# A change to a kernel

A Trainium2 kernel in raw Bass. Each change is traced through the code before it is run; then its result is given, and at the end why.

## The inputs

From the reference program:

~~~python
D_MODEL = 1024
BATCH = 1
SEQ = 2048
DEPTH = 1
DEC_BATCH = 1
DEC_SEQ = 512
PAST_LEN = 128
N_MIXERS = 4
D_FF = 4 * D_MODEL
EPS = 1e-6
POOL_WINDOWS = (2, 4, 8, 16)
N_POOL_GROUPS = len(POOL_WINDOWS)
POOL_GROUP = D_MODEL // N_POOL_GROUPS
CONV_WIDTH = 31
SGU_WIDTH = D_MODEL
SGU_HEADS = 4
SGU_HEAD_DIM = SGU_WIDTH // SGU_HEADS
SGU_CHUNK = 128
FNET_GROUPS = 4
FNET_GROUP = D_MODEL // FNET_GROUPS
N_POOL_LAYERS = (DEPTH - 0 + N_MIXERS - 1) // N_MIXERS
N_CONV_LAYERS = (DEPTH - 1 + N_MIXERS - 1) // N_MIXERS
N_SGU_LAYERS = (DEPTH - 2 + N_MIXERS - 1) // N_MIXERS
N_FNET_LAYERS = (DEPTH - 3 + N_MIXERS - 1) // N_MIXERS
kernel_name = "interleaved_pool_conv_sgu_fourier_encoder"
_drawn_inputs = setup_inputs
def setup_inputs(seed: int = 0) -> dict:
    key = jax.random.key(seed)
    ks = jax.random.split(key, 32)
    D = D_MODEL
    def nrm(k, shape, scale):
        return jax.random.normal(k, shape, jnp.float32) * scale
    def gain(k, shape):
        return 1.0 + 0.05 * jax.random.normal(k, shape, jnp.float32)
    return {
        "x_prompt": nrm(ks[0], (BATCH, SEQ, D), 1.0),
        "x_sample": nrm(ks[1], (DEC_BATCH, DEC_SEQ, D), 1.0),
        "norm_mix_g": gain(ks[2], (DEPTH, D)),
        "norm_mlp_g": gain(ks[3], (DEPTH, D)),
        "w_up": nrm(ks[4], (DEPTH, D, D_FF), D ** -0.5),
        "w_down": nrm(ks[5], (DEPTH, D_FF, D), D_FF ** -0.5),
        "final_norm_g": gain(ks[6], (D,)),
        "pool_w": nrm(ks[7], (N_POOL_LAYERS, N_POOL_GROUPS, POOL_GROUP, POOL_GROUP), POOL_GROUP ** -0.5),
        "pool_scale": gain(ks[8], (N_POOL_LAYERS, D)),
        "conv_w_in": nrm(ks[9], (N_CONV_LAYERS, D, 2 * D), D ** -0.5),
        "conv_b_in": nrm(ks[10], (N_CONV_LAYERS, 2 * D), 0.02),
        "conv_dw": nrm(ks[11], (N_CONV_LAYERS, CONV_WIDTH, D), CONV_WIDTH ** -0.5),
        "conv_dw_b": nrm(ks[12], (N_CONV_LAYERS, D), 0.02),
        "conv_ln_g": gain(ks[13], (N_CONV_LAYERS, D)),
        "conv_ln_b": nrm(ks[14], (N_CONV_LAYERS, D), 0.02),
        "conv_w_out": nrm(ks[15], (N_CONV_LAYERS, D, D), D ** -0.5),
        "conv_b_out": nrm(ks[16], (N_CONV_LAYERS, D), 0.02),
        "sgu_w_in": nrm(ks[17], (N_SGU_LAYERS, D, 2 * SGU_WIDTH), D ** -0.5),
        "sgu_b_in": nrm(ks[18], (N_SGU_LAYERS, 2 * SGU_WIDTH), 0.02),
        "sgu_ln_g": gain(ks[19], (N_SGU_LAYERS, SGU_WIDTH)),
        "sgu_ln_b": nrm(ks[20], (N_SGU_LAYERS, SGU_WIDTH), 0.02),
        "sgu_ws": nrm(ks[21], (N_SGU_LAYERS, SGU_HEADS, SGU_CHUNK, SGU_CHUNK), SGU_CHUNK ** -0.5),
        "sgu_bs": gain(ks[22], (N_SGU_LAYERS, SGU_HEADS, SGU_CHUNK)),
        "sgu_w_out": nrm(ks[23], (N_SGU_LAYERS, SGU_WIDTH, D), SGU_WIDTH ** -0.5),
        "sgu_b_out": nrm(ks[24], (N_SGU_LAYERS, D), 0.02),
        "fnet_w_out": nrm(ks[25], (N_FNET_LAYERS, D, D), D ** -0.5),
        "fnet_b_out": nrm(ks[26], (N_FNET_LAYERS, D), 0.02),
    }
def setup_inputs(seed=0):
    import zlib
    import numpy as np
    out = dict(_drawn_inputs(seed))
    spreads = {}
    factors = {}
    for name, (base, spread) in spreads.items():
        noise = np.random.default_rng([zlib.crc32(name.encode()), seed]).standard_normal(out[name].shape)
        drawn = base * np.exp(spread * noise) if base else spread * noise
        out[name] = __import__('jax').numpy.asarray(drawn.astype(out[name].dtype))
    for name, factor in factors.items():
        out[name] = (out[name] * factor).astype(out[name].dtype)
    return out
~~~

## The kernel

This version passes the check below. Parts that the changes do not touch are left out, as marked.

~~~python
from contextlib import ExitStack
import concourse.bass as bass
from concourse import mybir
from concourse.alu_op_type import AluOpType as ALU
P = 128
D = 1024
F = 4096
GT = 512
GROUPS = 5
EPS = 1e-6
WINDOWS = 4
WC = D // WINDOWS
CT = WC // P
HALO = 8
HT = GT + 2 * HALO
NORMS = GT // P + 1
DT = D // P
TT = GT // P
HALF = 512
NH = D // HALF
RING = 4
SPREADS = TT + 1
FP = 4
PAIRS = F // (FP * P)
STEPS = GROUPS * PAIRS
UPS = STEPS * FP
FT = 2
P1, P5, P6, P3, P7, P2, P4 = range(7)
OPENS = (P1, P5, P2)
TAKES = {P1: (0, 0), P5: (1, 1), P6: (0, 1), P3: (0, 1), P7: (1, 1), P2: (0, 0), P4: (1, 0)}
FIRSTS = (P1, P5, P6, P4)
# ... lines 32 to 38 stand in the diff
CUTS = [P - HALO + i * INNER for i in range(TT)]
OUT_AT = [0] + CUTS
OUT_N = [b - a for a, b in zip(OUT_AT, CUTS + [GT])]
ROW_AT = [0] + [c - HALO for c in CUTS]
ROW_N = [min(P, GT + HALO - at) for at in ROW_AT]
TILES = len(OUT_AT)
BAND = OUT_N[0]
TILE_ORDER = (0, 1, 4, 2, 3)
ACT_TILES = (0, 1, 4)
DVE_TILES = (2, 3)
LAST = GROUPS - 1
SLOTS = D // WC
WARM_UP = (20, 18)
BETWEEN = {0: 18, 1: 20}
FIRST = 0
FIRST_OUTS = WINDOWS * TT
STATS_STEP = 2
WINDOW_STEP = 3
MIXED_STEP = 7
SUM_STEPS = [sum(v + 2 for v in range(w)) for w in range(WINDOWS + 1)]
def is_boundary(n):
    return n > 0 and n % PAIRS == 0
def ring_turns():
    turns, at = {}, 0
    for n in range(STEPS + 1):
        for k in range(NP if n > 0 else 0):
            turns[NP * (n - 1) + k] = at
            at += 1
# ... lines 67 to 73 stand in the diff
    return q - W_SLOTS - W_MORE if q >= CACHED + W_MORE else None
def build(nc, x, halos, x_turned, w_up, w_down, pool_w, pool_scale, g_mix, g_mlp, g_fin, ends, bands, ident_in,
          w_cache, pw_cache, out):
    f32 = mybir.dt.float32
    f32r = mybir.dt.float32r
    ACT = mybir.ActivationFunctionType
    pool_w_v = pool_w.rearrange("g (t p) e -> p (g t) e", p=P)
    ctx = ExitStack()
    with ctx:
        def sb(name, shape, dt=f32):
            return ctx.enter_context(nc.sbuf_tensor(name, shape, dt))
        def pb(name, shape):
            return ctx.enter_context(nc.psum_tensor(name, shape, f32))
        def sem(name):
            return ctx.enter_context(nc.semaphore(name))
        with ExitStack() as rooms:
            def room(name, shape, dt=f32):
                return rooms.enter_context(nc.sbuf_tensor(name, shape, dt))
            first_x = room("first_x", [P, TILES, D])
            band = room("band", [P, 2, WINDOWS, BAND])
            band_x = room("band_x", [P, TILES, WINDOWS, BAND])
        h2_hi = sb("h2_hi", [P, DT, GT], f32r)
        h2_lo = sb("h2_lo", [P, DT, GT], f32r)
        a_slot = sb("a_slot", [P, A_SLOTS, 2, 2, GT // 2], f32r)
        with ExitStack() as rooms:
            pw_hi = rooms.enter_context(nc.sbuf_tensor("pw_hi", [P, WINDOWS * CT, WC], f32r))
            pw_lo = rooms.enter_context(nc.sbuf_tensor("pw_lo", [P, WINDOWS * CT, WC], f32r))
        with ExitStack() as rooms:
            w_more = rooms.enter_context(nc.sbuf_tensor("w_more", [P, W_MORE, 2, 2, HALF], f32r))
        wd_raw = sb("wd_raw", [P, FP, D])
        with ExitStack() as rooms:
            x1n = rooms.enter_context(nc.sbuf_tensor("x1n", [P, TT, D], f32))
        sums = [sb(f"sums{i}", [P, CT, HT]) for i in range(2)]
        dt_hi = sb("dt_hi", [P, CT, GT], f32r)
        dt_lo = sb("dt_lo", [P, CT, GT], f32r)
        w_slot = sb("w_slot", [P, W_SLOTS, 2, 2, HALF], f32r)
        wu_raw = sb("wu_raw", [P, FT, DT, P])
# ... lines 111 to 116 stand in the diff
        halo_room = sb("halo_room", [P, D])
        xt = sb("xt", [P, 2, CT, HT])
        rs_b = sb("rs_b", [P, HT])
        end_scale = sb("end_scale", [P, WINDOWS, CT, 2, HALO])
        pw_slot = sb("pw_slot", [P, 2, CT, WC], f32r)
        with ExitStack() as rooms:
            t_sum = rooms.enter_context(nc.sbuf_tensor("t_sum", [P, 2, HALF], f32))
        g_fin_b = sb("g_fin_b", [P, NH, HALF])
        g_mix_c = sb("g_mix_c", [P, DT])
        g_mlp_c = sb("g_mlp_c", [P, DT])
        ident = sb("ident", [P, P])
        power = sb("power", [P, NORMS])
        eps = sb("eps", [P, NORMS])
        warm = sb("warm", [P, 1])
        warm_square = sb("warm_square", [P, 1])
        ms_x = sb("ms_x", [P, NORMS])
        me_x = sb("me_x", [P, NORMS])
        rs_x = sb("rs_x", [P, NORMS])
        ms_m = sb("ms_m", [P, TT])
        ms_part = sb("ms_part", [P, WINDOWS, TT])
        me_m = sb("me_m", [P, TT])
        rs_m = sb("rs_m", [P, TT])
        ms_f = sb("ms_f", [P, TT])
        me_f = sb("me_f", [P, TT])
        rs_f = sb("rs_f", [P, TT])
        xh = halo_room[0:2 * HALO, :]
        rs_diag = halo_room[:, 0:GT + 2 * HALO]
        ones = halo_room[:, D - P:D]
        junk = dt_hi[:, :, :].rearrange("p c t -> p (c t)")
        c_flat = c_acc[:, :, :, :].rearrange("p k j e -> p (k j e)")
        pw_raw = c_flat[:, 0:2 * D].rearrange("p (q e) -> p q e", e=WC)
        scale_b = c_flat[:, 2 * D:3 * D]
        first_squares = c_flat[:, 3 * D:4 * D]
        row_squares = [a_raw[:, i // 2, 2 * (i % 2):2 * (i % 2) + 2, :].rearrange("p f t -> p (f t)")
                       for i in range(TT)] + [junk]
        first_dt = [(dt_hi[:, :, :], dt_lo[:, :, :])] + [(w_slot[:, i, 0, :, :], w_slot[:, i, 1, :, :])
                                                       for i in range(WINDOWS - 1)]
        up_ps = pb("up_ps", [P, FT, HALF])
        ring_ps = pb("ring_ps", [P, RING, HALF])
        mix_ps = pb("mix_ps", [P, 2, HALF])
        first_banks = [mix_ps[:, :, :], up_ps[:, :, :], ring_ps[:, 0:2, :], ring_ps[:, 2:4, :]]
        def first_out_bank(w, j):
            if w == 0:
                return (mix_ps if j < 2 else up_ps)[:, j % 2, :]
            return ring_ps[:, j, :]
        def h2_bank(m, d):
            if m is FIRST and d % 6 > 1:
                return ring_ps[:, d % 6 - 2, :]
            return mix_ps[:, d % (6 if m is FIRST else 2), :]
        def a_quad(n, r, k):
            return a_raw[:, n % 2, 2 * k:2 * k + 2, r * GT // 2:(r + 1) * GT // 2]
        def b_quad(k, h):
            return wd_raw[:, 2 * k:2 * k + 2, h * HALF:(h + 1) * HALF]
        def x_quad(r, h):
            return xr[:, 2 * r:2 * r + 2, h * HALF:(h + 1) * HALF]
        def c_quad(r, h):
            return c_acc[:, 2 * r + h, :, :]
        def out_rows(j):
            return c_acc[:, 2 * (j // 2):2 * (j // 2) + 2, j % 2, :]
        def a_source(q):
# ... lines 177 to 185 stand in the diff
        def ring_pair(r):
            return ring_ps[:, 2 * (r % 2):2 * (r % 2) + 2, :]
        scale_in = sem("scale_in")
        out_moved = [sem(f"out_moved{r}") for r in range(2)]
        g_mix_in = sem("g_mix_in")
        gain_in = sem("gain_in")
        g_fin_in = sem("g_fin_in")
        ident_loaded = sem("ident_loaded")
        const_set = sem("const_set")
        pool_scaled = sem("pool_scaled")
        pool_hi = sem("pool_hi")
        pool_lo = sem("pool_lo")
        wu_in = [sem(f"wu_in{i}") for i in range(FT)]
        wu_hi_done = sem("wu_hi_done")
        wu_lo_done = sem("wu_lo_done")
        raw_in = [sem(f"raw_in{k}") for k in range(2)]
        t_done = sem("t_done")
        w_hi_done = sem("w_hi_done")
        w_lo_done = sem("w_lo_done")
        w_stored = [sem(f"w_stored{i}") for i in range(W_SLOTS)]
        w_in = [sem(f"w_in{i}") for i in range(W_SLOTS + W_MORE)]
        up_done = sem("up_done")
        relu_done = sem("relu_done")
        sq_done = sem("sq_done")
        s_done = sem("s_done")
        a_hi_done = sem("a_hi_done")
        a_lo_done = sem("a_lo_done")
        ring_full = sem("ring_full")
        ring_read = sem("ring_read")
        half_full = sem("half_full")
        half_read = sem("half_read")
        pool_full = sem("pool_full")
        pool_read = sem("pool_read")
# ... lines 219 to 234 left out
        first_lo_done = sem("first_lo_done")
        first_rs_m_done = sem("first_rs_m_done")
        first_x1n = [sem(f"first_x1n{h}") for h in range(NH)]
        ms_x_done = sem("ms_x_done")
        me_x_done = sem("me_x_done")
        rs_x_done = sem("rs_x_done")
        diag_done = sem("diag_done")
        rs_spread = sem("rs_spread")
        rs_b_done = sem("rs_b_done")
        xt_in = [sem(f"xt_in{i}") for i in range(2)]
        xt_scaled = sem("xt_scaled")
        summed = sem("summed")
        diff_done = sem("diff_done")
        dt_hi_done = sem("dt_hi_done")
        dt_lo_done = sem("dt_lo_done")
        ms_part_done = sem("ms_part_done")
        ms_m_done = sem("ms_m_done")
        me_m_done = sem("me_m_done")
        rs_m_done = sem("rs_m_done")
        x1n_done = sem("x1n_done")
        transposed = sem("transposed")
        h2_hi_done = sem("h2_hi_done")
        h2_lo_done = sem("h2_lo_done")
        ms_f_done = sem("ms_f_done")
        me_f_done = sem("me_f_done")
        rs_f_done = sem("rs_f_done")
        final_done = sem("final_done")
        block = ctx.enter_context(nc.Block())
        def loads_of_slot(q):
            return sum(1 for p in range(CACHED, q + 1) if weight_slot(p) == weight_slot(q))
        def stores_of_slot(q):
            return sum(1 for p in range(min(q, CACHED)) if weight_slot(p) == weight_slot(q))
        @block.sync
# ... lines 268 to 274 stand in the diff
                if not 0 <= q < CACHED:
                    return
                sp.wait_ge(w_lo_done, q + 1)
                sp.dma_start(w_cache[q], w_operand(q).rearrange("p s k e -> p (s k e)").bitcast(f32)
                             ).then_inc(w_stored[weight_slot(q)], 16)
            def load_w(q):
                if not CACHED <= q < PRODUCTS:
                    return
                before, i = slot_before(q), weight_slot(q)
                if before is None:
                    sp.wait_ge(w_lo_done, CACHED)
                else:
                    sp.wait_ge(ring_full, TURN[before] + 1)
                sp.wait_ge(w_stored[q % CACHED % W_SLOTS], 16 * (q % CACHED // W_SLOTS + 1))
                if before is not None and before < CACHED:
                    sp.wait_ge(w_stored[i], 16 * stores_of_slot(q))
                sp.dma_start(w_operand(q).rearrange("p s k e -> p (s k e)").bitcast(f32),
                             w_cache[q % CACHED]).then_inc(w_in[i], 16)
            def load_rows(m):
                for j in range(TT):
                    sp.dma_start(xr[:, j, :], x[m, j * P:(j + 1) * P, :]).then_inc(xr_in[j], 16)
            def load_ends(m):
                if m > 1:
                    sp.wait_ge(summed, SUM_STEPS[WINDOWS] * (m - 1))
                sp.dma_start(end_scale[:, :, :, :, :], ends[m]).then_inc(ends_in, 16)
            def load_halos(m):
                if m > 1:
                    sp.wait_ge(rs_spread, SPREADS * (m - 1))
                sp.dma_start(xh[:, :], halos[m]).then_inc(halo_in, 16)
            def load_turned(m, w):
                v = WINDOWS * (m - 1) + w
                if v >= 2:
                    sp.wait_ge(diff_done, v - 1)
                sp.dma_start(xt[:, w % 2, :, :], x_turned[m - 1, w]).then_inc(xt_in[w % 2], 16)
            def load_pool_w(m, w):
                if WINDOWS * (m - 1) + w > 0:
                    sp.wait_ge(pool_full, WINDOWS * (m - 1) + w)
                sp.dma_start(pw_slot[:, :, :, :].rearrange("p s c e -> p (s c e)").bitcast(f32),
                             pw_cache[w]).then_inc(pw_slot_in, 16)
            def store(g):
                for j in range(TT):
                    sp.wait_ge(final_done, TT * g + j + 1)
                    sp.dma_start(out[g, j * P:(j + 1) * P, :].rearrange("p (h e) -> p h e", h=NH),
                                 out_rows(j)).then_inc(out_moved[j // 2], 16)
            x_rows = x.rearrange("g t d -> (g t) d")
            sp.dma_start(ident[:, :], ident_in).then_inc(ident_loaded, 16)
            for i in TILE_ORDER:
                sp.dma_start(first_x[0:ROW_N[i], i, :],
                             x_rows[ROW_AT[i]:ROW_AT[i] + ROW_N[i], :]).then_inc(first_in[i], 16)
                if i < 2:
                    sp.dma_start(band[:, i, :, :], bands[:, i, :, :]).then_inc(band_in[i], 16)
            sp.dma_start(g_mix_c[:, :], g_mix).then_inc(g_mix_in, 16)
            sp.dma_start(scale_b, pool_scale.partition_broadcast(P)).then_inc(scale_in, 16)
            for w in range(WINDOWS):
                part = slice(w * CT, (w + 1) * CT)
                sp.dma_start(pw_raw[:, part, :], pool_w_v[:, part, :]).then_inc(pw_in[w], 16)
            load_rows(0)
            sp.dma_start(g_mlp_c[:, :], g_mlp).then_inc(gain_in, 16)
            sp.wait_ge(pool_lo, WINDOWS)
            for s, part in enumerate((pw_hi, pw_lo)):
                sp.dma_start(pw_cache[:, :, s, :].rearrange("w p e -> p w e"),
                             part[:, :, :].rearrange("p (w c) e -> p w (c e)", c=CT).bitcast(f32)
                             ).then_inc(pw_stored, 16)
            sp.wait_ge(pw_stored, 32)
            sp.wait_ge(first_full, FIRST_OUTS)
            load_raw(0, 0)
            load_raw(0, 1)
            def step(n):
                q0 = NP * (n - 1)
                g, s = n // PAIRS, n % PAIRS
                mixes = g < LAST
                if mixes and s == STATS_STEP:
                    sp.wait_ge(ring_read, TURN[NP * PAIRS * g + P4] + 1)
                    load_rows(g + 1)
                    load_halos(g + 1)
                    load_ends(g + 1)
# ... lines 351 to 358 stand in the diff
                    load_raw(n, 0)
                store_w(q0 + 5)
                load_w(q0 + 7)
                if 0 < n < PAIRS:
                    load_raw(n, 1)
                store_w(q0 + 6)
                load_w(q0 + 8)
                store_w(q0 + 7)
# ... lines 367 to 372 stand in the diff
                    load_turned(g + 1, s - WINDOW_STEP + 2)
                if is_boundary(n):
                    if n == PAIRS:
                        sp.wait_ge(w_lo_done, CACHED)
# ... lines 377 to 384 stand in the diff
                sp.wait_ge(out_moved[r], 16 * (TT // 2) * GROUPS)
        @block.scalar
        def _(act):
            def load_wu(u):
                if u >= UPS:
                    return
                s, f = u // FP % PAIRS, u % FP
                if u >= FT:
                    act.wait_ge(wu_lo_done, u - FT + 1)
                act.dma_start(wu_raw[:, u % FT, :, :], w_up[2 * s + f // FT, f % FT]).then_inc(wu_in[u % FT], 16)
            def split_wu(u):
                if u >= UPS:
                    return
                act.wait_ge(wu_in[u % FT], 16 * (u // FT + 1))
                if u >= FT:
                    act.wait_ge(up_done, u - FT + 1)
                nc.scalar.copy(wu_hi[:, u % FT, :, :], wu_raw[:, u % FT, :, :]).then_inc(wu_hi_done, 1)
                load_wu(u + 1)
            def split_w(q):
# ... lines 404 to 413 stand in the diff
                    act.wait_ge(ring_full, TURN[slot_before(q)] + 1)
                    act.wait_ge(w_stored[weight_slot(q)], 16 * stores_of_slot(q))
                nc.scalar.copy(w_operand(q)[:, 0, :, :], w_source(q)).then_inc(w_hi_done, 1)
            def split_a(q):
                if not 0 <= q < PRODUCTS:
                    return
                n, k = q // NP, q % NP
                if k in S_PLACE:
                    act.wait_ge(s_done, 4 * n + S_PLACE[k])
                act.wait_ge(sq_done, FP * n + (2 if k == P1 else FP))
                if q >= A_SLOTS:
                    act.wait_ge(ring_full, TURN[q - A_SLOTS] + 1)
                nc.scalar.copy(a_slot[:, q % A_SLOTS, 0, :, :], a_source(q)).then_inc(a_hi_done, 1)
            def activate(u):
                n, f = u // FP, u % FP
                a = a_raw[:, n % 2, f, :]
                act.wait_ge(up_done, u + 1)
                if n >= 2:
                    act.wait_ge(a_lo_done, NP * (n - 1))
                nc.scalar.activation(a, up_ps[:, u % FT, :], ACT.Relu).then_inc(relu_done, 1)
                act.wait_ge(relu_done, u + 1)
                nc.scalar.activation(a, a, ACT.Square).then_inc(sq_done, 1)
            def mean_square(src, dst, rows=P, squares=junk):
                return nc.scalar.activation(squares[0:rows, :], src, ACT.Square, scale=D ** -0.5, accum_out=dst)
            def row_stats(m):
                for j in range(NORMS):
                    act.wait_ge(*((xr_in[j], 16 * (m + 1)) if j < TT else (halo_in, 16 * m)))
                    if j > 0:
                        act.wait_ge(ms_x_done, NORMS * (m - 1) + j)
                    rows, src = (P, xr[:, j, :]) if j < TT else (2 * HALO, xh[:, :])
                    mean_square(src, ms_x[0:rows, j:j + 1], rows).then_inc(ms_x_done, 1)
            def keep_rs(m):
# ... lines 446 to 471 left out
            def final_stats(g, r):
                squares = dt_hi[:, :, :]
                for j in (2 * r, 2 * r + 1):
                    if g == LAST and j == 2:
                        act.wait_ge(half_read, 1)
                    else:
                        act.wait_ge(ring_read, TURN[NP * (PAIRS * (g + 1) - 1) + (P2, P4)[r]] + 1)
# ... lines 479 to 506 left out
            for i in (4, 2):
                act.wait_ge(first_rs_done, TILE_ORDER.index(i) + 1)
                n = ROW_N[i]
                nc.scalar.activation(band_x[0:n, i, :, 0:OUT_N[i]], band[0:n, 1, :, 0:OUT_N[i]], ACT.Copy,
                                     scale=rs_x[0:n, i:i + 1]).then_inc(band_scaled[i], 1)
            split_pool_w(0)
            load_wu(0)
            first_split(0)
            first_split(1)
            split_pool_w(1)
            first_split(2)
            first_split(3)
            split_pool_w(2)
            split_pool_w(3)
            first_mixed_stats(0)
            split_wu(0)
            for i in range(1, WINDOWS):
                first_mixed_stats(i)
            for j, h in ((0, 0), (3, 0), (0, 1)):
                c = slice(h * HALF, (h + 1) * HALF)
                act.wait_ge(first_rs_m_done, j // 2 + 1)
                nc.scalar.activation(x1n[:, j, c], xr[:, j, c], ACT.Copy,
                                     scale=rs_m[:, j:j + 1]).then_inc(first_x1n[h], 1)
            act.wait_ge(gain_in, 16)
            for d in range(DT):
                split_h2(FIRST, d)
                if d == DT // 2:
                    split_wu(1)
            def step(n):
                q0 = NP * (n - 1)
                g, s = n // PAIRS, n % PAIRS
                mixes, w = g < LAST, s - WINDOW_STEP
                windows = mixes and 0 <= w < WINDOWS
# ... lines 540 to 548 stand in the diff
                    mixed_stats(g + 1)
# ... lines 550 to 558 stand in the diff
                    norm_mixed(g + 1)
                activate(4 * n + 2)
                split_wu(4 * n + 4)
# ... lines 562 to 574 stand in the diff
                split_h2(g, 0)
                split_h2(g, 1)
# ... lines 577 to 593 stand in the diff
                activate(4 * n + 1)
                split_wu(4 * n + 3)
                final_stats(g - 1, 0)
                split_a(q0 + NP + P1)
                final_stats(g - 1, 1)
                activate(4 * n + 2)
                split_wu(4 * n + 4)
                activate(4 * n + 3)
                split_wu(4 * n + 5)
                split_a(q0 + NP + P5)
            for n in range(STEPS):
                if is_boundary(n):
                    boundary(n)
                else:
                    step(n)
            for k in range(2, NP):
                split_a(NP * (STEPS - 1) + k)
            final_stats(LAST, 0)
            final_stats(LAST, 1)
        @block.vector
        def _(dve):
            def split_wu(u):
                if u >= UPS:
                    return
                dve.wait_ge(wu_hi_done, u + 1)
                nc.vector.tensor_tensor(wu_lo[:, u % FT, :, :], wu_raw[:, u % FT, :, :],
                                        wu_hi[:, u % FT, :, :].bitcast(f32), ALU.subtract).then_inc(wu_lo_done, 1)
            def split_w(q):
                if not 0 <= q < CACHED:
                    return
                hi, lo = (w_operand(q)[:, s, :, :] for s in range(2))
                dve.wait_ge(w_hi_done, q + 1)
                nc.vector.tensor_tensor(lo, w_source(q), hi.bitcast(f32), ALU.subtract).then_inc(w_lo_done, 1)
            def split_a(q):
                if not 0 <= q < PRODUCTS:
                    return
                i = q % A_SLOTS
                dve.wait_ge(a_hi_done, q + 1)
                nc.vector.tensor_tensor(a_slot[:, i, 1, :, :], a_source(q), a_slot[:, i, 0, :, :].bitcast(f32),
                                        ALU.subtract).then_inc(a_lo_done, 1)
# ... lines 634 to 657 stand in the diff
                s = s_sum[:, :, :]
                before = {P5: NP * (n - 1) + P7, P6: NP * n + P5, P3: NP * n + P6, P7: NP * n + P3}[k]
                if before >= 0:
                    dve.wait_ge(a_lo_done, before + 1)
                if k == P5:
                    dve.wait_ge(sq_done, FP * (n + 1))
                    nc.vector.tensor_tensor(s, a_quad(n, 1, 0), a_quad(n, 1, 1), ALU.add).then_inc(s_done, 1)
                elif k == P6:
                    dve.wait_ge(s_done, 4 * n + 1)
                    nc.vector.tensor_tensor(s, s, a_quad(n, 0, 0), ALU.subtract).then_inc(s_done, 1)
                elif k == P3:
                    dve.wait_ge(s_done, 4 * n + 2)
                    nc.vector.tensor_tensor(s, a_quad(n, 0, 1), s, ALU.subtract).then_inc(s_done, 1)
                elif k == P7:
                    nc.vector.tensor_tensor(s, a_quad(n, 0, 0), a_quad(n, 1, 0), ALU.subtract).then_inc(s_done, 1)
            def evict(q):
                n, k = q // NP, q % NP
                g, s = n // PAIRS, n % PAIRS
                r, (row, col) = TURN[q], TAKES[k]
                dst, src = c_quad(row, col), ring_pair(r)
                first = s == 0 and k in FIRSTS
                if first and g > 0:
                    dve.wait_ge(out_moved[row], 16 * (TT // 2) * g)
                if k not in FIRSTS:
                    dve.wait_ge(ring_read, TURN[q - k + {P3: P6, P7: P5, P2: P1}[k]] + 1)
                if q == PRODUCTS - 1:
                    dve.wait_ge(half_full, 1)
                    nc.vector.tensor_tensor(dst[:, 0, :], src[:, 0, :], dst[:, 0, :], ALU.add).then_inc(half_read, 1)
                    dve.wait_ge(ring_full, r + 1)
                    nc.vector.tensor_tensor(dst[:, 1, :], src[:, 1, :], dst[:, 1, :], ALU.add).then_inc(ring_read, 1)
                    return
                dve.wait_ge(ring_full, r + 1)
                nc.vector.tensor_tensor(dst, src, x_quad(row, col) if first else dst, ALU.add).then_inc(ring_read, 1)
# ... lines 691 to 734 left out
            def subtract_own(m, w):
                dve.wait_ge(summed, SUM_STEPS[WINDOWS] * (m - 1) + SUM_STEPS[w + 1])
                s = sums[w % 2][:, :, HALO:HALO + GT]
                nc.vector.scalar_tensor_tensor(s, s, 0.5 ** (w + 1), xt[:, w % 2, :, HALO:HALO + GT],
                                               ALU.mult, ALU.subtract).then_inc(diff_done, 1)
            def split_pooled(m, w):
                dve.wait_ge(dt_hi_done, WINDOWS * (m - 1) + w + 1)
                nc.vector.tensor_tensor(dt_lo[:, :, :], sums[w % 2][:, :, HALO:HALO + GT],
                                        dt_hi[:, :, :].bitcast(f32), ALU.subtract).then_inc(dt_lo_done, 1)
            def split_h2(m, d):
                dve.wait_ge(h2_hi_done, DT * m + d + 1)
                nc.vector.scalar_tensor_tensor(h2_lo[:, d, :], h2_bank(m, d), g_mlp_c[:, d:d + 1],
                                               h2_hi[:, d, :].bitcast(f32),
                                               ALU.mult, ALU.subtract).then_inc(h2_lo_done, 1)
# ... lines 749 to 777 left out
            def first_split(w):
                hi, lo = first_dt[w]
                for c in range(CT):
                    dve.wait_ge(first_hi_done, CT * w + c + 1)
                    nc.vector.tensor_tensor(lo[:, c, :], first_banks[w][:, c, :], hi[:, c, :].bitcast(f32),
                                            ALU.subtract).then_inc(first_lo_done, 1)
            dve.wait_ge(scale_in, 16)
            dve.wait_ge(g_mix_in, 16)
            for w in range(WINDOWS - 1):
                scale_pool_w(w)
            first_split(0)
            first_split(1)
            scale_pool_w(WINDOWS - 1)
            first_split(2)
            first_split(3)
            for j in range(TT):
                dve.wait_ge(xr_in[j], 16)
            for w in range(WINDOWS):
                first_add_pooled(w)
            for j, h in ((1, 0), (1, 1), (2, 0), (2, 1), (3, 1)):
                c = slice(h * HALF, (h + 1) * HALF)
                dve.wait_ge(first_rs_m_done, j // 2 + 1)
                nc.vector.tensor_scalar(x1n[:, j, c], xr[:, j, c], rs_m[:, j:j + 1], None,
                                        ALU.mult).then_inc(first_x1n[h], 1)
            dve.wait_ge(gain_in, 16)
            for d in range(DT):
                split_h2(FIRST, d)
            dve.wait_ge(wu_lo_done, FT)
            def step(n):
                q0 = NP * (n - 1)
                g, s = n // PAIRS, n % PAIRS
                w = s - WINDOW_STEP
                windows = g < LAST and 0 <= w < WINDOWS
                split_wu(4 * n + 2)
                if n > 0:
# ... lines 813 to 823 stand in the diff
                split_wu(4 * n + 3)
# ... lines 825 to 834 stand in the diff
                    window_sum(g + 1, w, 2)
                    window_sum(g + 1, w, 3)
                split_wu(4 * n + 4)
                if n > 0:
                    evict(q0 + P7)
                    split_a(q0 + P4)
                if windows:
                    scale_ends(g + 1, w)
                    subtract_own(g + 1, w)
                if n > 0:
# ... lines 845 to 856 stand in the diff
                    evict(q0 + P4)
                if windows:
                    add_pooled(g + 1, w)
                if g < LAST and s == STATS_STEP:
                    set_diag(g + 1)
# ... lines 862 to 897 stand in the diff
                evict(q0 + P2)
                split_wu(4 * n + 3)
                evict(q0 + P4)
                split_a(q0 + NP + P1)
                finish(g - 1, 0)
                split_wu(4 * n + 4)
                finish(g - 1, 1)
                split_wu(4 * n + 5)
                sum_a(n, P5)
                split_a(q0 + NP + P5)
                sum_a(n, P6)
            for n in range(STEPS):
                if is_boundary(n):
                    boundary(n)
                else:
                    step(n)
            q0 = NP * (STEPS - 1)
            sum_a(STEPS - 1, P6)
            evict(q0 + P1)
            split_a(q0 + P6)
            sum_a(STEPS - 1, P3)
            evict(q0 + P5)
            split_a(q0 + P3)
            sum_a(STEPS - 1, P7)
            evict(q0 + P6)
            split_a(q0 + P7)
            evict(q0 + P3)
            split_a(q0 + P2)
            evict(q0 + P7)
            split_a(q0 + P4)
            evict(q0 + P2)
            evict(q0 + P4)
# ... lines 930 to 932 left out
        def _(pool):
# ... lines 934 to 962 left out
            for w in range(WINDOWS):
                part = slice(w * CT, (w + 1) * CT)
                pool.wait_ge(pool_hi, w + 1)
                nc.gpsimd.tensor_tensor(pw_lo[:, part, :], pw_raw[:, part, :], pw_hi[:, part, :].bitcast(f32),
                                        ALU.subtract).then_inc(pool_lo, 1)
            def split_first_wu(u):
                pool.wait_ge(wu_hi_done, u + 1)
                nc.gpsimd.tensor_tensor(wu_lo[:, u, :, :], wu_raw[:, u, :, :], wu_hi[:, u, :, :].bitcast(f32),
                                        ALU.subtract).then_inc(wu_lo_done, 1)
# ... lines 972 to 997 left out
        def _(pe):
# ... lines 999 to 1009 left out
            def product(q):
                r, a, w = TURN[q], q % A_SLOTS, w_operand(q)
                pe.wait_ge(a_lo_done, q + 1)
                if q < CACHED:
                    pe.wait_ge(w_lo_done, q + 1)
# ... lines 1015 to 1018 left out
                opens = q % NP in OPENS
# ... lines 1020 to 1105 left out
            def step(n):
                q0 = NP * (n - 1)
# ... lines 1108 to 1124 left out
            def boundary(n):
                q0 = NP * (n - 1)
# ... lines 1127 to 1145 left out
            for k in range(NP):
                product(NP * (STEPS - 1) + k)
# ... lines 1148 to 1171 left out
def kernel(x_prompt, x_sample, norm_mix_g, norm_mlp_g, w_up, w_down, final_norm_g, pool_w, pool_scale, **unused):
# ... lines 1173 to 1201 left out
    w_cache = nc.dram_tensor("w_cache", (CACHED, P, 4 * HALF), mybir.dt.float32, kind="Internal").ap()
# ... lines 1203 to 1208 left out
~~~

## The check

Each version is built for the chip and then run in the instruction-level simulator with its race detector on. The run must end, and the outputs must be finite and agree with the reference within bounds. A version can fail by a data race, a semaphore race, a deadlock, NaN or inf, wrong values, a read of memory that it has not written, or a refusal by the build. The simulator fills memory that was never written with NaN and refuses most reads of bytes that still belong to an earlier tile.

## Change 1, to the kernel above

~~~diff
--- before.py
+++ after.py
@@ -32,7 +32,7 @@
 NP = 7
 PRODUCTS = STEPS * NP
 A_SLOTS = 2
-W_SLOTS = 3
+W_SLOTS = 4
 W_MORE = 2
 CACHED = PAIRS * NP
 INNER = P - 2 * HALO
@@ -67,7 +67,7 @@
     return turns
 TURN = ring_turns()
 def weight_slot(q):
-    return q % W_SLOTS if q < CACHED else (3, 4, 2, 0, 1)[(q - CACHED) % (W_SLOTS + W_MORE)]
+    return q % W_SLOTS if q < CACHED else (4, 5, 0, 1, 2, 3)[(q - CACHED) % (W_SLOTS + W_MORE)]
 def slot_before(q):
     if q < CACHED:
         return q - W_SLOTS if q >= W_SLOTS else None
@@ -111,6 +111,7 @@
         wu_hi = sb("wu_hi", [P, FT, DT, P], f32r)
         wu_lo = sb("wu_lo", [P, FT, DT, P], f32r)
         a_raw = sb("a_raw", [P, 2, FP, GT])
+        t_next = sb("t_next", [P, 2, HALF])
         s_sum = sb("s_sum", [P, 2, GT // 2])
         c_acc = sb("c_acc", [P, 4, 2, HALF])
         xr = sb("xr", [P, TT, D])
@@ -177,9 +178,10 @@
             return {P5: s_sum[:, :, :], P6: s_sum[:, :, :], P3: s_sum[:, :, :], P7: s_sum[:, :, :],
                     P1: a_quad(q // NP, 0, 0), P4: a_quad(q // NP, 1, 1), P2: a_quad(q // NP, 0, 1)}[q % NP]
         def w_source(q):
-            return {P5: t_sum[:, :, :], P6: t_sum[:, :, :], P4: t_sum[:, :, :],
+            return {P5: t_sum[:, :, :], P6: t_next[:, :, :], P4: t_sum[:, :, :],
                     P1: b_quad(0, 0), P3: b_quad(1, 1), P7: b_quad(0, 1), P2: b_quad(1, 0)}[q % NP]
         S_PLACE = {P5: 1, P6: 2, P3: 3, P7: 4}
+        T_PLACE = {P5: 1, P6: 2, P7: 3, P4: 4}
         def w_operand(q):
             i = weight_slot(q)
             return w_slot[:, i, :, :, :] if i < W_SLOTS else w_more[:, i - W_SLOTS, :, :, :]
@@ -268,7 +270,7 @@
         def _(sp):
             def load_raw(n, k):
                 if n > 0:
-                    sp.wait_ge(t_done, 4 * (n - 1) + (2 if k == 0 else 4))
+                    sp.wait_ge(t_done, 4 * (n - 1) + (3 if k == 0 else 4))
                     sp.wait_ge(w_lo_done, NP * (n - 1) + (P7 if k == 0 else P2) + 1)
                 sp.dma_start(wd_raw[:, 2 * k:2 * k + 2, :], w_down[2 * n + k]).then_inc(raw_in[k], 16)
             def store_w(q):
@@ -351,8 +353,6 @@
                     load_turned(g + 1, 0)
                     load_turned(g + 1, 1)
                     load_pool_w(g + 1, 0)
-                store_w(q0 + 3)
-                load_w(q0 + 5)
                 store_w(q0 + 4)
                 load_w(q0 + 6)
                 if 0 < n < PAIRS:
@@ -367,6 +367,8 @@
                 load_w(q0 + 9)
                 store_w(q0 + 8)
                 load_w(q0 + 10)
+                store_w(q0 + 9)
+                load_w(q0 + 11)
                 if mixes and WINDOW_STEP <= s < WINDOW_STEP + WINDOWS - 1:
                     load_pool_w(g + 1, s - WINDOW_STEP + 1)
                 if mixes and WINDOW_STEP <= s < WINDOW_STEP + WINDOWS - 2:
@@ -377,8 +379,8 @@
                         sp.dma_start(g_fin_b[:, :, :].rearrange("p h e -> p (h e)"),
                                      g_fin.partition_broadcast(P)).then_inc(g_fin_in, 16)
                     store(n // PAIRS - 1)
-                store_w(q0 + 9)
-                load_w(q0 + 11)
+                store_w(q0 + 10)
+                load_w(q0 + 12)
             for n in range(STEPS + 1):
                 step(n)
             for r in range(2):
@@ -404,10 +406,8 @@
                 if not 0 <= q < CACHED:
                     return
                 n, k = q // NP, q % NP
-                if k in (P5, P6, P4):
-                    act.wait_ge(t_done, 4 * n + {P5: 1, P6: 3, P4: 4}[k])
-                elif k == P7:
-                    act.wait_ge(t_done, 4 * n + 2)
+                if k in T_PLACE:
+                    act.wait_ge(t_done, 4 * n + T_PLACE[k])
                 else:
                     act.wait_ge(raw_in[0 if k == P1 else 1], 16 * (n + 1))
                 if q >= W_SLOTS:
@@ -540,9 +540,9 @@
                 activate(4 * n)
                 split_wu(4 * n + 2)
                 split_a(q0 + 2)
-                split_w(q0 + 3)
+                split_w(q0 + 4)
                 split_a(q0 + 3)
-                split_w(q0 + 4)
+                split_w(q0 + 5)
                 if mixes and s == WINDOW_STEP:
                     keep_rs(g + 1)
                 if mixes and s == MIXED_STEP:
@@ -550,9 +550,10 @@
                 activate(4 * n + 1)
                 split_wu(4 * n + 3)
                 split_a(q0 + 4)
-                split_w(q0 + 5)
+                split_w(q0 + 6)
                 split_a(q0 + 5)
-                split_w(q0 + 6)
+                if n > 0:
+                    split_w(q0 + 7)
                 if mixes and s == STATS_STEP:
                     row_stats(g + 1)
                 if mixes and s == MIXED_STEP:
@@ -562,13 +563,17 @@
                 split_a(q0 + 6)
                 if windows:
                     split_pooled(g + 1, w)
-                split_w(q0 + 7)
+                if n > 0:
+                    split_w(q0 + 8)
                 split_a(q0 + 7)
-                split_w(q0 + 8)
+                if n == 0:
+                    split_w(P1)
+                    split_w(P5)
+                split_w(q0 + 9)
                 activate(4 * n + 3)
                 split_wu(4 * n + 5)
                 split_a(q0 + 8)
-                split_w(q0 + 9)
+                split_w(q0 + 10)
             def boundary(n):
                 q0 = NP * (n - 1)
                 g = n // PAIRS
@@ -577,17 +582,16 @@
                 split_a(q0 + P6)
                 split_h2(g, 2)
                 split_h2(g, 3)
-                split_w(q0 + P3)
+                split_w(q0 + P7)
                 split_h2(g, 4)
                 split_h2(g, 5)
                 split_a(q0 + P3)
-                split_w(q0 + P7)
+                split_w(q0 + P2)
                 split_h2(g, 6)
                 split_h2(g, 7)
                 split_a(q0 + P7)
-                split_w(q0 + P2)
+                split_w(q0 + P4)
                 split_a(q0 + P2)
-                split_w(q0 + P4)
                 activate(4 * n)
                 split_wu(4 * n + 2)
                 split_a(q0 + P4)
@@ -634,24 +638,25 @@
             def sum_w(n, k):
                 if n >= PAIRS:
                     return
-                t = t_sum[:, :, :]
+                t, t2 = t_sum[:, :, :], t_next[:, :, :]
                 if k == P5:
                     dve.wait_ge(raw_in[0], 16 * (n + 1))
                     if n > 0:
                         dve.wait_ge(w_lo_done, NP * (n - 1) + P4 + 1)
                     nc.vector.tensor_tensor(t, b_quad(0, 1), b_quad(0, 0), ALU.subtract).then_inc(t_done, 1)
+                elif k == P6:
+                    dve.wait_ge(raw_in[1], 16 * (n + 1))
+                    if n > 0:
+                        dve.wait_ge(w_lo_done, NP * (n - 1) + P6 + 1)
+                    dve.wait_ge(t_done, 4 * n + 1)
+                    nc.vector.tensor_tensor(t2, b_quad(1, 1), t, ALU.subtract).then_inc(t_done, 1)
                 elif k == P7:
-                    dve.wait_ge(raw_in[1], 16 * (n + 1))
-                    dve.wait_ge(t_done, 4 * n + 1)
+                    dve.wait_ge(t_done, 4 * n + 2)
                     nc.vector.tensor_tensor(b_quad(0, 1), b_quad(1, 1), b_quad(0, 1), ALU.subtract).then_inc(t_done, 1)
-                elif k == P6:
+                elif k == P4:
                     dve.wait_ge(w_lo_done, NP * n + P5 + 1)
-                    dve.wait_ge(t_done, 4 * n + 2)
-                    nc.vector.tensor_tensor(t, b_quad(1, 1), t, ALU.subtract).then_inc(t_done, 1)
-                elif k == P4:
-                    dve.wait_ge(w_lo_done, NP * n + P6 + 1)
                     dve.wait_ge(t_done, 4 * n + 3)
-                    nc.vector.tensor_tensor(t, b_quad(1, 0), t, ALU.subtract).then_inc(t_done, 1)
+                    nc.vector.tensor_tensor(t, b_quad(1, 0), t2, ALU.subtract).then_inc(t_done, 1)
             def sum_a(n, k):
                 if not 0 <= n < STEPS:
                     return
@@ -813,11 +818,11 @@
                     evict(q0 + P1)
                     split_a(q0 + P6)
                     sum_a(n - 1, P3)
-                    split_w(q0 + P3)
+                    split_w(q0 + 4)
                     evict(q0 + P5)
                     split_a(q0 + P3)
                     sum_a(n - 1, P7)
-                    split_w(q0 + P7)
+                    split_w(q0 + 5)
                 if windows and w > 0:
                     window_sum(g + 1, w, 0)
                     window_sum(g + 1, w, 1)
@@ -825,10 +830,11 @@
                 if n > 0:
                     evict(q0 + P6)
                     split_a(q0 + P7)
-                    split_w(q0 + P2)
+                    split_w(q0 + 6)
                     evict(q0 + P3)
                     split_a(q0 + P2)
-                    split_w(q0 + P4)
+                    sum_w(n, P5)
+                    split_w(q0 + 7)
                 if windows:
                     if w == 0:
                         window_sum(g + 1, w, 0)
@@ -845,12 +851,14 @@
                     evict(q0 + P2)
                 if windows:
                     split_pooled(g + 1, w)
-                sum_w(n, P5)
-                split_w(q0 + NP + P1)
+                if n == 0:
+                    sum_w(n, P5)
+                    split_w(P1)
+                split_w(q0 + 8)
+                sum_w(n, P6)
                 split_a(q0 + NP + P1)
-                split_w(q0 + NP + P5)
+                split_w(q0 + 9)
                 sum_w(n, P7)
-                sum_w(n, P6)
                 split_wu(4 * n + 5)
                 sum_a(n, P5)
                 if n > 0:
@@ -862,36 +870,33 @@
                 split_a(q0 + NP + P5)
                 if not is_boundary(n + 1):
                     sum_a(n, P6)
-                    split_w(q0 + NP + P6)
-                    sum_w(n, P4)
+                split_w(q0 + 10)
+                sum_w(n, P4)
             def boundary(n):
                 q0 = NP * (n - 1)
                 g = n // PAIRS
                 split_h2(g, 0)
                 split_h2(g, 1)
                 sum_a(n - 1, P6)
-                split_w(q0 + P6)
                 evict(q0 + P1)
                 split_h2(g, 2)
                 split_h2(g, 3)
                 split_a(q0 + P6)
                 sum_a(n - 1, P3)
-                sum_w(n - 1, P4)
-                split_w(q0 + P3)
+                split_w(q0 + P7)
                 evict(q0 + P5)
                 split_h2(g, 4)
                 split_h2(g, 5)
                 split_a(q0 + P3)
                 sum_a(n - 1, P7)
                 evict(q0 + P6)
-                split_w(q0 + P7)
+                split_w(q0 + P2)
                 split_h2(g, 6)
                 split_h2(g, 7)
                 split_a(q0 + P7)
-                split_w(q0 + P2)
+                split_w(q0 + P4)
                 evict(q0 + P3)
                 split_a(q0 + P2)
-                split_w(q0 + P4)
                 split_wu(4 * n + 2)
                 evict(q0 + P7)
                 split_a(q0 + P4)
~~~

### Trace

1. Hunks in order.
- `W_SLOTS` 3 to 4: resizes `w_slot`, `w_stored`, `w_in`.
- `weight_slot`: a six-entry table for q >= CACHED.
- New SBUF buffer `t_next` [P, 2, 512].
- `w_source`: P6 reads `t_next`; new `T_PLACE`.
- `load_raw(n, 0)`: its t_done wait goes from +2 to +3.
- SP step: stores cover q0+4..q0+10, loads q0+6..q0+12.
- ACT `split_w`: waits by `T_PLACE`; calls one product later in step and boundary.
- `sum_w`: order P5, P6, P7, P4, with P6 into `t_next`.
- DVE step and boundary: split_w and sum_w calls moved.

2. Constants: PAIRS = 8, STEPS = 40, CACHED = 56, PRODUCTS = 280, and P1..P4 = 0..6 in the order P1, P5, P6, P3, P7, P2, P4.

3. Space, in bytes per partition. The early rooms take 20480 + 3840 + 9600 = 33920, below the 40960 of `h2_hi`, `h2_lo` and `a_slot` that reuse them. `pw_hi`/`pw_lo`, `w_more` and `wd_raw` share 16384, giving 57344. `sums` 8448 and `dt_*` 8192 give 73984, covering `x1n`. `w_slot` is now 32768: 106752. `wu_*` 24576: 131328. `a_raw`: 147712. `t_next` 4096: 151808. `s_sum`: 153856. `c_acc`: 170240. `xr`: 186624. `halo_room`: 190720. `xt` 8448: 199168. `rs_b` 2112: 201280. `end_scale` 512: 201792. `pw_slot`: 205888. `t_sum`/`g_fin_b`: 209984. Gains 64 and `ident` 512: 210560. The small statistics take 268, or about 480 if each is padded to 32. The total is about 211040. The Trainium skill's SBUF page gives about 208 KiB usable, 212992. It fits with nearly 2 KB left.

4. Do the slots agree with `slot_before`? For q < 56 the predecessor is q-4, the same slot mod 4. q = 56 and 57 get slots 4 and 5 with None. q = 58 gets slot 0, predecessor 52, 52 % 4 = 0; 59/53 slot 1; 60/54 slot 2; 61/55 slot 3; 62/56 slot 4. The period of six continues to 279. They agree.

5. Is every product split once, in order, on both engines? The counters `w_hi_done` and `w_lo_done` depend on it.
- ACT n = 0 (q0 = -7): q0+4..6 are negative, 7 and 8 are guarded, then 0, 1, 2, 3. n = 1: 4..10. n = 7 (q0 = 42): 46..52. Boundary 8 (q0 = 49): 53, 54, 55.
- DVE n = 0: q0+7 sits in an `n > 0` block, then `split_w(P1)`, q0+8 = 1, 2, 3. n = 1: 4..10. Boundary: 53, 54, 55.
- SP stores n = 0: 0..3; n = 1: 4..10; n = 8: 53, 54, 55. Loads at n = 8: 56..61; n = 9: 62..68.
Neither a gap nor a repeat.

6. Hazards on `t_sum`. P5 of n writes it after `w_lo_done` >= 7n, so P4 of n-1 is split on both engines. P6 reads it after `t_done` >= 4n+1. P4 overwrites it after `w_lo_done` >= 7n+2 (P5 split, the ACT read included through `w_hi_done`) and `t_done` >= 4n+3 (P6's read finished). Every reader is waited for.

7. Hazards on `t_next`. The first write is P6 of n = 0, and ACT reads it only after `t_done` >= 2. Rewriting at n waits for P6's split of n-1 and for `t_done` >= 4n+1, which is past 4n, where P4 of n-1 read `t2`. The DVE split's own read-after-write goes through `w_hi_done`, and P4's read of `t2` through 4n+3. All operands are fp32 in SBUF from partition 0, legal for VectorE.

8. The in-place P7 writes `b_quad(0, 1)` after `t_done` >= 4n+2, past P5's read. Its input from `raw_in[1]` was awaited by P6 just before on the same engine. ACT reads it at 4n+3. The algebra is unchanged: P6 = b11-(b01-b00), P4 = b10-P6.

9. Does `load_raw` overwrite live bytes? Half 0 is read by P1's split, P5's sum (1), P7's sum (3) and P7's split. The waits 4(n-1)+3 and P7+1 cover them. P6 reads only half 1. Half 1 waits for four sums and P2+1, which covers P3 and P2. At n = 1 these are t_done 3 and 4, w_lo_done 5 and 6.

10. Deadlock on ACT? `split_w(q0+4)` needs product q0, which `split_a(q0+2)` just before already awaited. The pairing holds throughout: split_w 5 after split_a 3, 6 after 4, 7 after 5, 8 after 6, 9 after 7, 10 after 8. Products q0..q0+3 have weights from the previous step, so none waits on a later split.

11. Deadlock between ACT and the sums? ACT's P5 (q0+8) needs `t_done` 4n+1; DVE reaches that sum after `split_a(q0+5)`, which precedes q0+8 on ACT too. ACT's P6 (q0+9) needs 4n+2, and DVE runs it before its `split_a(q0+7)`, so ACT can reach q0+9. P3 (q0+10) needs only raw_in[1]. P7 and P4 (next q0+4, q0+6) need 4n+3 and 4n+4, both summed in step n. At n = 0, ACT's order 0, 1, 2 meets DVE's P5 sum, splits 0 and 1, P6 sum. At n = 7 the P4 sum now lies outside the `is_boundary` condition, so the boundary's q = 55 finds `t_done` 32. No cycle is visible.

12. SP's part. `split_w(q0+4)` needs the store of q0, issued in step n-1, which covers q0-3..q0+3. In step n, `load_raw(n, 0)` follows `store_w(q0+4)`, before DVE's P5 sum needs it. At n = 3 the `load_pool_w` and `load_turned` waits precede only `store_w(q0+10)`, whose slot is wanted again at next q0+7. The store semaphore has one transfer in flight, since ACT waits 16*stores_of_slot(q) before the slot's next split, which heeds the DMA page's warning about sharing a semaphore.

13. Turnover to loads at n = 8. `load_w(56)` waits `w_lo_done` 56, so `wd_raw`, which lies under `w_more`, is finished. It stands before `store_w(55)`, but split 55 needs only the 13 earlier slot-3 stores, the last being 51 from n = 7. q = 58 waits product 52 and 14 stores; 52 was stored at n = 7. 59, 60 and 61 wait for 53, 54, 55, stored earlier in SP's list. `load_w(60)` before the `g_fin_b` load needs product 54, while DVE's `finish` comes after `evict(q0+P4)`; no loop. At n = 16, `load_w(117)` follows the group's store, and product 117 belongs to n = 17. `g_fin_b` replaces `t_sum` after w_lo_done 56.

14. The early use of `w_slot` 0..2 by `first_dt`: ACT's `split_w(0)` follows `split_h2(FIRST, d)`, whose inputs are the normalised rows that need the pooled products. Slot 3 has no earlier user. The PE's wait on `w_in` for loaded products is left out (lines 1015 to 1018), so it is not judged.

15. Nothing printed fails. The riskiest new access is P4's overwrite of `t_sum` while P5 may still be splitting, closed by `dve.wait_ge(w_lo_done, NP * n + P5 + 1)`. Space is the next risk, with about 2 KB spare. The forecast is a pass.

Verdict before the run: it passes the check (chance of passing: 87 in 100).

### Result

The version passed the check.

## Why change 1 passed

A near version deadlocked:

~~~text
DeadlockException: Deadlock detected!
simulate(): machine quiescent with 7 timeline(s) still parked — deadlock:
  Core 0: DVE waits for ACT, ACT waits for DVE.
  Core 0: DVE is stuck at I-4596 (TensorTensor, kernel.py:630): w_hi_done (Sem118) is 22 and must be >= 23. ACT I-1479 (TensorCopy, kernel.py:416) would add 1, but comes 2 instructions after I-1475, where ACT is stuck; 33 more instructions would add to it.
  Core 0: ACT is stuck at I-1475 (TensorCopy, kernel.py:456): diff_done (Sem191) is 0 and must be >= 1. DVE I-4601 (TensorScalarPtr, kernel.py:743) would add 1, but comes 3 instructions after I-4596, where DVE is stuck; 15 more instructions would add to it.
[cut]
~~~

From that version to this one:

~~~diff
--- before.py
+++ after.py
@@ -845,5 +845,4 @@
                     evict(q0 + P7)
                     split_a(q0 + P4)
-                    split_w(q0 + 8)
                 if windows:
                     scale_ends(g + 1, w)
@@ -856,5 +855,5 @@
                     sum_w(n, P5)
                     split_w(P1)
-                    split_w(P5)
+                split_w(q0 + 8)
                 sum_w(n, P6)
                 split_a(q0 + NP + P1)
~~~

The easiest place to break was the order of one weight split against the window work at `s == WINDOW_STEP`. ACT runs `split_pooled(g + 1, w)`, stuck in the near version on `diff_done`, and only afterwards `split_w(q0 + 8)`, which raises `w_hi_done`. DVE must therefore issue `subtract_own`, which raises `diff_done`, before its own `split_w(q0 + 8)`, which waits by `dve.wait_ge(w_hi_done, q + 1)`.

The near version had DVE's `split_w(q0 + 8)` before `if windows:`. At n = 3, q0 = 14, so q = 22 and DVE needed `w_hi_done` 23 while it stood at 22. ACT was parked one call earlier in program order, needing `diff_done` 1 from DVE's I-4601, which sits 3 instructions after the stuck I-4596. The message names both waits, so the cycle is certain.

In this version the call stands after `subtract_own` and DVE's `split_pooled`, and before `sum_w(n, P6)`. DVE then publishes `diff_done` first, ACT passes its pooled split, and product 22's high half follows. At n = 0 the same call gives q = 1, replacing the explicit `split_w(P5)`, so no product is skipped.

The deciding rule comes from the code and the message: two in-order engines must meet crossing waits in compatible order. The simulator's pass does not settle behaviour on a chip.

The trace in hindsight. The forecast was right. Step 5, each product split once and in order, and steps 10 and 11, on ACT and DVE order, carried it. Step 11's "No cycle is visible" is true but rests on `t_done`, `raw_in[1]` and the order of the `split_a` calls: the crossing of `diff_done` with `w_hi_done` through `split_pooled` and `subtract_own`, the pair that hung the near version, was never traced. Step 3's total recounts to 211040 bytes with padding, and the build accepted it. Step 14's dependence of `split_h2` on the pooled products rests partly on left-out lines; the PE's waits on `w_in`, which step 14 names, are left out as well, and the pass settles both for the simulator only.

To carry over. When a change moves a wait-carrying split on one in-order engine, list the other waits that its partner engine meets before the matching increment, including those of unrelated work such as the window sums, and check that those of their producers that are on the first engine stand earlier there.
